# A change to a kernel

A Trainium2 kernel in raw Bass. Each change is traced through the code before it is run; then its result is given, and at the end why.

## The inputs

From the reference program:

~~~python
D_MODEL = 1024
BATCH = 1
SEQ = 256
DEPTH = 2
N_A_LAYERS = DEPTH // 2
N_B_LAYERS = DEPTH - N_A_LAYERS
CHUNK = 128
A_EXPAND = 2
A_WIDTH = A_EXPAND * D_MODEL
A_GROUPS = 16
A_GROUP_DIM = A_WIDTH // A_GROUPS
HEAD_DIM = 64
N_Q_HEADS = D_MODEL // HEAD_DIM
N_KV_HEADS = max(1, N_Q_HEADS // 8)
Q_PER_KV = N_Q_HEADS // N_KV_HEADS
B_WIDTH = N_Q_HEADS * HEAD_DIM
KV_WIDTH = N_KV_HEADS * HEAD_DIM
WINDOW = 128
ROPE_THETA = 10000.0
EPS = 1e-5
N_MIXERS = 2
N_RET_LAYERS = (DEPTH + 1) // 2
N_MLA_LAYERS = DEPTH // 2
DN_ALPHA = (2.0 * DEPTH) ** 0.25
DN_BETA = (8.0 * DEPTH) ** -0.25
LN_EPS = 1e-5
ROPE_BASE = 10000.0
RET_HEADS = 4
RET_DK = D_MODEL // RET_HEADS
RET_DV = 2 * RET_DK
RET_HK = RET_HEADS * RET_DK
RET_HV = RET_HEADS * RET_DV
RET_IN = 2 * RET_HK + 2 * RET_HV
RET_CHUNK = 128
MLA_HEADS = 8
MLA_NOPE = 128
MLA_ROPE = 64
MLA_VDIM = 128
MLA_Q_RANK = 384
MLA_KV_RANK = 256
MLA_IN = MLA_Q_RANK + MLA_KV_RANK + MLA_ROPE
MLA_QBLOCK = 128
PEER_HEADS = 8
def setup_inputs(seed=0):
    out = dict(first_inputs(seed))
    for name, value in second_inputs(seed + 1).items():
        if name != "x":
            out[name + "_2"] = value
    return out
def setup_inputs(seed=0):
    import zlib
    import numpy as np
    out = dict(_drawn_inputs(seed))
    spreads = {}
    factors = {'a_norm_g': 5.345,
     'a_ln_g': 8.0,
     'a_ln_b': 8.0,
     'a_bs': 8.0,
     'kv_norm_g': 8.0,
     'b_kv': 4.573,
     'b_norm_g': 8.0,
     'b_bq': 8.0,
     'b_sinks': 3.894,
     'ret_gn_g_2': 8.0,
     'ret_gn_b_2': 8.0,
     'mla_q_norm_2': 8.0,
     'mla_kv_norm_2': 8.0,
     'peer_u_2': 2.94}
    for name, (base, spread) in spreads.items():
        noise = np.random.default_rng([zlib.crc32(name.encode()), seed]).standard_normal(out[name].shape)
        drawn = base * np.exp(spread * noise) if base else spread * noise
        out[name] = __import__('jax').numpy.asarray(drawn.astype(out[name].dtype))
    for name, factor in factors.items():
        out[name] = (out[name] * factor).astype(out[name].dtype)
    return out
~~~

## The kernel

This version passes the check below. Parts that the changes do not touch are left out, as marked.

~~~python
from contextlib import ExitStack
import numpy as np
import concourse.bass as bass
from concourse import mybir
P = 128
T = 256
NB = T // P
D = 1024
DC = D // P
W_A = 2048
RING = 2
SPLIT = 4
GATED = 28
# ... lines 14 to 19 left out
PK_H, NKEYS, TOPK = 8, 128, 16
# ... lines 21 to 45 left out
def attention_stages(name):
    return [(f"{name}_{kind}{k}", 1) for kind, k in attention_order(name)]
X_STAGES = [
# ... lines 49 to 56 left out
def first_index(stages):
    at, out = 0, {}
    for name, n in stages:
        out[name] = at
        at += n
    return out, at
SLAB0, N_SLABS = first_index(SLAB_STAGES)
X0, _ = first_index(X_STAGES)
# ... lines 65 to 72 left out
def tiles_before(slab):
    return sum(1 for name, count in SLAB_STAGES for n in range(count)
               if gives_tile(name, n) and SLAB0[name] + n < slab and (SLAB0[name] + n) % 4 == slab % 4)
# ... lines 76 to 82 left out
def build(nc, h_kept, slabs, x_in, cols_in, rows_in, ws_in, keys_in, pos_row, pos_col, rope_in, diff_in, out):
    f32, u32, i32 = mybir.dt.float32, mybir.dt.uint32, mybir.dt.int32
    f32r = mybir.dt.float32r
    ALU, ACT, AX = mybir.AluOpType, mybir.ActivationFunctionType, mybir.AxisListType
    ctx = ExitStack()
    with ctx:
        def sb(name, shape, dt=f32):
            return ctx.enter_context(nc.sbuf_tensor(name, shape, dt))
        made = {}
        def sem(name):
            if name not in made:
                made[name] = ctx.enter_context(nc.semaphore(name))
            return made[name]
        def twin(name, shape, dt, other):
            return nc.alloc_sbuf_tensor_at(name, shape, dt, offset=other)
        def here():
            return (nc.sbuf_base + 31) // 32 * 32
        big_at = here()
        big = sb("big", [P, NKEYS * T])
# ... lines 102 to 109 stand in the diff
        ident = sb("ident", [P, P])
        iota = sb("iota", [P, P])
        picksT = sb("picksT", [P, 3, T])
        cols = sb("cols", [P, N_COLS])
        rope_row = sb("rope_row", [P, NB, 2, 32])
        st = sb("st", [P, 8, 6])
        mv = sb("mv", [P, 8, 2])
        rstd = sb("rstd", [P, 8])
        mx = sb("mx", [P, 32])
        negm = sb("negm", [P, 32])
# ... lines 120 to 126 stand in the diff
                return a
            names = "abcd"[:len(shape)]
            return a.rearrange(f"p ({' '.join(names)}) -> p {' '.join(names)}",
                               **dict(zip(names[1:], shape[1:])))
        def area(off, *shape):
            return shaped(big[:, off:off + int(np.prod(shape))], shape)
        def area_r(name, off, *shape):
            return shaped(twin(name, [P, int(np.prod(shape))], f32r, big_at + 4 * off)[:, :], shape)
        def col(name, i):
            return cols[:, COL0[name] + i:COL0[name] + i + 1]
        def bc(ap, axis, n):
            shape = list(ap.shape)
            shape.insert(axis, n)
# ... lines 140 to 150 left out
        hKV_hi = area_r("hKV_hi", 26624, DC, T)
        hKV_lo = area_r("hKV_lo", 17152, DC, T)
# ... lines 153 to 164 left out
        B_qT = area(5888, DC, T)
# ... lines 166 to 170 left out
        B_gT = area(21248, DC, T)
        B_yT = area(23296, DC, T)
        B_yh = area_r("B_yh", 0, DC, T)
        B_yl = area_r("B_yl", 2048, DC, T)
# ... lines 175 to 205 left out
        M_oTh = area_r("M_oTh", 21248, DC, T)
        M_oTl = area_r("M_oTl", 25856, DC, T)
# ... lines 208 to 211 left out
        K_eq = area(28672, PK_H, TOPK, TOPK)
        keysT = area(28672, 16, NKEYS)
        K_top = area(30720, 16, TOPK)
        K_iu = area(30976, 16, TOPK).bitcast(u32)
        K_if = area(31232, 16, TOPK)
        K_ts = area(31488, PK_H, TOPK)
        K_pu = area(31616, PK_H, TOPK).bitcast(u32)
        K_au = area(31744, PK_H, TOPK).bitcast(u32)
        K_af = area(31872, PK_H, TOPK)
        K_sum = mx[:, 0:PK_H]
        K_ungated = big[:, GATED * 512:]
        assert GATED * 512 <= 22528 and GROUPS == 2 * 32 and GATED + 32 <= 64
# ... lines 224 to 229 stand in the diff
        slab_loaded = [[sem(f"slab_loaded{i}_{half}") for half in range(2)] for i in range(RING)]
        hi_ready = sem("hi_ready")
        split_ready = sem("split_ready")
        half_done = sem("half_done")
        g_free = [sem(f"g_free{i}") for i in range(4)]
        x_full = sem("x_full")
        x_free = [sem(f"x_free{i}") for i in range(4)]
        dve_step, act_step, pool_step = sem("dve_step"), sem("act_step"), sem("pool_step")
        block = ctx.enter_context(nc.Block())
        def fours(eng, n):
            if n % 4 or n < 8:
                for j in range(n):
                    yield j, j
            else:
                with eng.Fori(0, n // 4) as it:
                    for j in range(4):
                        yield j, it * 4 + j
        def at(n, size):
            return bass.ds(n * size, size) if not isinstance(n, int) else slice(n * size, (n + 1) * size)
# ... lines 249 to 251 left out
        def x_tile(eng, stage, i):
            x = X0[stage] + i
            eng.wait_ge(x_full, x + 1)
            return X[x % 4], x_free[x % 4]
        def x_read(eng, stage, i=None):
            tiles = range(max(0, XTILES[stage] - 4), XTILES[stage]) if i is None else [i]
            for k in tiles:
                x = X0[stage] + k
                eng.wait_ge(x_free[x % 4], x // 4 + 1)
        def g_tile(eng, stage, j, n):
            s = SLAB0[stage] + j
            eng.wait_ge(half_done, n * 2 + 2 * (SLAB0[stage] + 1))
            return G[s % 4], g_free[s % 4]
        def w_tile(eng, stage, g, b):
# ... lines 266 to 268 left out
            else:
                eng.wait_ge(half_done, 2 * (SLAB0[stage] + WIDE[stage] * (g + 1)))
            return G[s % 4], g_free[s % 4]
        def g_read(eng, stage):
            for n in range(max(0, SLABS[stage] - 4), SLABS[stage]):
                if gives_tile(stage, n):
                    s = SLAB0[stage] + n
                    eng.wait_ge(g_free[s % 4], tiles_before(s) + 1)
# ... lines 277 to 281 left out
        def _(sp):
# ... lines 283 to 289 left out
            with sp.Fori(1, N_SLABS // RING) as it:
                for j in range(RING):
                    for half in range(2):
                        sp.wait_ge(split_ready, it * (2 * RING) + (2 * (j - RING) + half + 1))
                        load(j, half, slabs[bass.ds(it * RING + j, 1)].rearrange("a p n -> (a p) n"))
# ... lines 295 to 304 left out
        def _(pe):
            def rounds(n):
# ... lines 307 to 309 left out
                else:
                    with pe.Fori(0, n // 4) as it:
                        for j in range(4):
                            yield j, it
            def half_ready(s, r, half):
                pe.wait_ge(split_ready, r * 8 + (2 * s + half + 1))
                return 2 * (s % 2) + half
            def bank_free(s, r):
                before = tiles_before(s)
                if before or not isinstance(r, int) or r:
                    pe.wait_ge(g_free[s % 4], r + before)
            def triple(out, stationary, moving, start, stop):
                (a_hi, a_lo), (b_hi, b_lo) = stationary, moving
                nc.tensor.matmul(out, a_hi, b_hi, start=start, stop=False, skip_group_check=True)
                nc.tensor.matmul(out, a_hi, b_lo, start=False, stop=False, skip_group_check=True)
                return nc.tensor.matmul(out, a_lo, b_hi, start=False, stop=stop, skip_group_check=True)
            def wide_half(stage, g, p, half, src, blocks):
                q = 2 * ((SLAB0[stage] + g * WIDE[stage] + p) % 2) + half
                for i in range(2):
                    c = 4 * p + 2 * half + i
                    for b in blocks:
                        last = triple(G[wide_slab(stage, g, b) % 4][:, :],
                                      [x[:, c, b * P:(b + 1) * P] for x in src],
                                      [x[:, q, i * 512:(i + 1) * 512] for x in (w_hi, w_lo)],
                                      c == 0, c == 4 * WIDE[stage] - 1)
                return last
            def project_wide(stage, src, ready=None, first=0):
                per, groups = WIDE[stage], SLABS[stage] // WIDE[stage]
                def inputs_ready(g, p, half):
                    half_ready(SLAB0[stage] + g * per + p, 0, half)
                    if ready is not None:
                        pe.wait_ge(ready, 2 * p + half + 1)
                for g in range(first, groups):
# ... lines 343 to 345 left out
                    for p in range(per - 2 if tail else per):
                        for half in range(2):
                            inputs_ready(g, p, half)
                            wide_half(stage, g, p, half, src, range(NB)).then_inc(half_done, 1)
                    if tail:
# ... lines 351 to 355 left out
                        for p in (per - 2, per - 1):
                            for half in range(2):
                                wide_half(stage, g, p, half, src, [1]).then_inc(half_done, 1)
            def lead_wide(stage, src, transpose_second, second_ready):
                bank_free(wide_slab(stage, 0, 0), 0)
                for p in range(2):
                    for half in range(2):
                        half_ready(SLAB0[stage] + p, 0, half)
# ... lines 364 to 368 left out
                for p in range(2):
                    for half in range(2):
                        wide_half(stage, 0, p, half, src, [1]).then_inc(half_done, 1)
            def project_slab(s, r, src, k, rows):
                hi, lo = src
                bank_free(s, r)
                bank = G[s % 4]
                for half in range(2):
                    q = half_ready(s, r, half)
                    kh = (k + 1) // 2
                    for i in range(kh if half == 0 else k - kh):
                        c = half * kh + i
                        for a in range(2):
                            act = [x[:, c, a * P:(a + 1) * P] if rows else x[:, c, :] for x in src]
                            w = [x[:, q, i * 256:(i + 1) * 256] if rows else x[:, q, i * 256 + a * P:i * 256 + (a + 1) * P]
                                 for x in (w_hi, w_lo)]
                            last = triple(bank[:, a * T:(a + 1) * T], act if rows else w, w if rows else act,
                                          c == 0 and a == 0, c == k - 1)
                    last.then_inc(half_done, 1)
            def row_block(s, src, b, half):
                q = 2 * (s % 2) + half
                for i in range(4):
                    c = 4 * half + i
                    last = triple(G[s % 4][:, b * T:(b + 1) * T], [x[:, c, b * P:(b + 1) * P] for x in src],
                                  [x[:, q, i * 256:(i + 1) * 256] for x in (w_hi, w_lo)],
                                  c == 0 and b == 0, c == DC - 1)
                return last
            def lead_rows(stage, src, transpose_second, second_ready):
                for s in (SLAB0[stage], SLAB0[stage] + 1):
                    bank_free(s, 0)
                    for half in range(2):
                        half_ready(s, 0, half)
                        row_block(s, src, 0, half)
                    if s == SLAB0[stage]:
                        transpose_second()
                second_ready()
# ... lines 405 to 410 stand in the diff
                    project_slab(s0 + j, r, src, k, rows)
            def project_rows(stage, src, k):
                project(stage, src, k, True)
            def project_cols(stage, src, k):
                project(stage, src, k, False)
            def x_begin(stage, i):
                x = X0[stage] + i
                if x >= 4:
                    pe.wait_ge(x_free[x % 4], x // 4)
                return X[x % 4]
            def transpose_rows(stage, src, chunks=DC, tiles=None):
                for i in range(XTILES[stage]) if tiles is None else tiles:
                    tile = x_begin(stage, i)
# ... lines 424 to 440 left out
            def attention(name, scores, transposes, values):
                for kind, k in attention_order(name):
                    stage = f"{name}_{kind}{k}"
# ... lines 444 to 458 left out
            hT = (hT_hi, hT_lo)
# ... lines 460 to 463 left out
            lead_wide("a_v", hT, lambda: transpose_block("a_tr", xs, "xs_a", 1), lambda: block_taken("a_tr", 1))
            project_wide("a_v", hT, first=1)
            project_cols("a_u", hT, DC)
# ... lines 467 to 476 left out
            project_cols("a_g", hT, DC)
# ... lines 478 to 480 left out
            lead_wide("b_q", hT, lambda: transpose_block("b_tr", xs, "xs_b", 1), lambda: pe.wait_ge(sem("b_rest"), 4))
            project_wide("b_q", hT, first=1)
            x_read(pe, "b_tr")
            project_rows("b_kv", (hKV_hi, hKV_lo), DC)
            project_cols("b_g", hT, DC)
# ... lines 486 to 526 left out
            lead_wide("r_v", hT, lambda: transpose_block("r_tr", h, "h_b", 1), lambda: block_taken("r_tr", 1))
            project_wide("r_v", hT, first=1)
            project_cols("r_qk", hT, DC)
            project_slab(SLAB0["r_g"], 0, hT, DC, False)
# ... lines 531 to 548 left out
            for n in (1, 2):
                project_slab(SLAB0["r_g"] + n, 0, hT, DC, False)
            for n in range(3, 8):
                project_slab(SLAB0["r_g"] + n, 0, hT, DC, False)
# ... lines 553 to 556 left out
            def experts(l):
# ... lines 558 to 560 left out
                project_cols(f"pq{l}", hT, DC)
# ... lines 562 to 564 left out
                    tile = x_begin(f"p_s{l}", i)
                    for a in range(4):
                        hc = 4 * (i % 4) + a
                        last = nc.tensor.matmul(tile[:, a * P:(a + 1) * P], K_q[:, hc, (i // 4) * P:(i // 4 + 1) * P],
                                                keysT[:, hc, :], start=True, stop=True)
                    last.then_inc(x_full, 1)
                project(f"u{l}", hT, DC, False, count=GATED)
                for b in range(NB):
                    pe.wait_ge(sem(f"picks{l}"), b + 1)
                    tile = x_begin(f"p_kt{l}", b)
                    for a in range(3):
                        last = nc.tensor.transpose(tile[:, a * P:(a + 1) * P], picks[:, b, a, :], ident[:, :])
                    last.then_inc(x_full, 1)
# ... lines 578 to 584 stand in the diff
                            pe.wait_ge(sem(f"hot1_{l}"), it * 8 + (2 * j + g + 1))
                            pe.wait_ge(sem(f"hot2_{l}"), it * 8 + (2 * j + g + 1))
                            for q in range(4):
                                last = nc.tensor.matmul(X[gate_bank(l, g)][:, q * P:(q + 1) * P], hot[:, 1, g, q, :],
# ... lines 589 to 595 stand in the diff
                def v_tile(j, a, i, start, stop):
                    b, d = i // 2, i % 2
                    act = [x[:, (2 * j + a) % 4, b * P:(b + 1) * P] for x in hT]
                    w = [x[:, 2 * ((s0 + j) % 2) + a, d * 512:(d + 1) * 512] for x in (w_hi, w_lo)]
                    return triple(X[(y0 + i) % 4][:, :], act, w, start, stop)
                def v_slab(j, r, first):
                    for a in range(2):
                        half_ready(s0 + j, r, a)
                        pe.wait_ge(sem(f"gated_split{l}"), r * 8 + (2 * j + a + 1))
                        for i in range(4):
                            last = v_tile(j, a, i, first and a == 0, False)
                        last.then_inc(half_done, 1)
                for j in range(4):
                    v_slab(j, 0, j == 0)
                with pe.Fori(1, 15) as it:
                    for j in range(4):
                        v_slab(j, it, False)
                for j in range(2):
                    v_slab(j, 15, False)
                for b in range(NB):
                    for j, a in ((2, 0), (2, 1), (3, 0), (3, 1)):
                        final = (j, a) == (3, 1)
                        if b == 0:
                            half_ready(s0 + j, 15, a)
# ... lines 620 to 624 left out
                        if b == 1 and not final:
                            last.then_inc(half_done, 1)
                pe.wait_ge(x_full, y0 + 4)
                pe.sem_inc(half_done, 1)
# ... lines 629 to 631 left out
            lead_rows("m_in", hT, lambda: transpose_block("m_tr", h, "h_ffn0", 1), lambda: block_taken("m_tr", 1))
            project_slab(SLAB0["m_in"] + 2, 0, hT, DC, True)
# ... lines 634 to 642 left out
            def half_used(stage, i):
                pe.wait_ge(x_full, X0[stage] + i + 1)
                pe.sem_inc(half_done, 1)
            for j in range(SLABS["m_q"]):
                for half in range(2):
                    q = half_ready(SLAB0["m_q"] + j, 0, half)
                    stage, i = ("m_qr", half) if j == 0 else ("m_qn", 2 * (j - 1) + half)
                    tile = x_begin(stage, i)
                    for c in range(3):
                        for a in range(2):
                            o = tile[:, a * T:(a + 1) * T]
                            if j == 0:
                                last = triple(o, [x[:, c, a * P:(a + 1) * P] for x in cT],
                                              [x[:, q, c * T:(c + 1) * T] for x in (w_hi, w_lo)],
                                              c == 0 and a == 0, c == 2)
                            else:
                                last = triple(o, [x[:, q, c * T + a * P:c * T + (a + 1) * P] for x in (w_hi, w_lo)],
# ... lines 660 to 662 left out
            for j in range(SLABS["m_kv"]):
                for half in range(2):
                    q = half_ready(SLAB0["m_kv"] + j, 0, half)
                    for a in range(2):
                        i = 4 * j + 2 * half + a
                        tile = x_begin("m_kv", i)
                        for c in range(2):
                            w0 = (2 * a + c) * T
                            k_w = [x[:, q, w0:w0 + P] for x in (w_hi, w_lo)]
                            v_w = [x[:, q, w0 + P:w0 + T] for x in (w_hi, w_lo)]
# ... lines 673 to 707 left out
        def _(act):
# ... lines 709 to 721 left out
            def split_half(s, half, r=0):
# ... lines 723 to 725 left out
                if n >= 0:
                    act.wait_ge(half_done, r * 8 + (n + 1))
                nc.scalar.activation(w_hi[:, 2 * j + half, :], ring[j][:, half * 1024:(half + 1) * 1024],
# ... lines 729 to 732 left out
            def slabs_of(stage, first=0, count=None):
                count = SLABS[stage] if count is None else count
                s0 = SLAB0[stage] + first
                if count % 4 or count < 8:
                    for j in range(count):
                        yield j, first + j
                        if s0 + j + RING < N_SLABS:
                            split(s0 + j + RING)
                else:
                    with act.Fori(0, count // 4) as it:
                        for j in range(4):
                            yield j, it * 4 + (first + j)
                            split(s0 + j + RING, it)
            def only_split(stage, first=0, count=None):
                for _ in slabs_of(stage, first, count):
# ... lines 748 to 754 left out
            def round_block(stage, to, b, g=None, done=None, after=None):
                for i in range(2):
                    tile, _ = x_tile(act, stage, 2 * b + i)
# ... lines 758 to 767 left out
            def seam(stage, name, following, first=None):
                s0 = SLAB0[following] if following else None
                only_split(stage, SLABS[stage] // 4 * 4 - 4 if stage[0] == "v" else 0,
                           2 if stage[0] == "v" else SLABS[stage] - 2)
                if following:
                    split_half(s0, 0)
                root_block(name, 0)
                if following:
                    split_half(s0, 1)
                    split_half(s0 + 1, 0)
                    split_half(s0 + 1, 1)
# ... lines 779 to 781 left out
            def round_T(stage, to, scale=None, tiles=4):
                for i in range(tiles):
                    tile, _ = x_tile(act, stage, i)
# ... lines 785 to 796 left out
            def take_cols(stage, dst, func=ACT.Copy, every=1, first=0, count=None):
                for j, n in slabs_of(stage, first, count):
                    if j % every == 0:
                        tile, free = g_tile(act, stage, (first + j) % 4, n)
                        nc.scalar.activation(flat(dst)[:, at(n, 512)], tile[:, :], func).then_inc(free, 1)
# ... lines 802 to 816 left out
            def take_rows(stage, dst, every=1):
                for j, n in slabs_of(stage):
                    if j % every == 0:
                        tile, free = g_tile(act, stage, j, n)
                        nc.scalar.activation(dst[:, :, at(n, 256)], tile[:, :].rearrange("p (b n) -> p b n", b=NB),
                                             ACT.Copy).then_inc(free, 1)
            def attention(name, sinks, from_psum=None, round_to=None):
                for kind, k in attention_order(name):
                    stage = f"{name}_{kind}{k}"
# ... lines 826 to 842 left out
                    elif round_to is not None:
                        tile, _ = x_tile(act, stage, 0)
# ... lines 845 to 851 left out
            round_block("a_tr", hT_hi, 0, "a_g")
            split_half(1, 0)
            split_half(1, 1)
            round_block("a_tr", hT_hi, 1, "a_g")
# ... lines 856 to 879 left out
            for i in range(8):
                s = SLAB0["a_g"] + i
                act.wait_ge(half_done, 2 * (s + 1))
                nc.scalar.activation(G[s % 4][:, :], G[s % 4][:, :], ACT.Silu).then_inc(sem("a_silu"), 1)
                split(s + RING)
                act.wait_ge(sem("a_times"), i + 1)
                nc.scalar.activation(flat(A_yh[:, 2 * i:2 * i + 2, :]), G[s % 4][:, :], ACT.Copy
                                     ).then_inc(sem("a_rounded"), 1)
            def keep_residual(b):
                for g in range(2):
                    s = wide_slab("a_out", g, b)
                    act.wait_ge(sem("xs_b"), 2 * b + g + 1)
                    nc.scalar.activation(h[:, b, g * 512:(g + 1) * 512], G[s % 4][:, :], ACT.Copy).then_inc(g_free[s % 4], 1)
            seam("a_out", "b", "b_q", lambda: (keep_residual(0), round_block("b_tr", hT_hi, 0, "b_g")))
            keep_residual(1)
            round_block("b_tr", hT_hi, 1, "b_g")
# ... lines 896 to 908 left out
            seam("b_out", "fin", "r_v", lambda: round_block("r_tr", hT_hi, 0))
            round_block("r_tr", hT_hi, 1)
# ... lines 911 to 924 left out
            for n in range(3, 8):
                take_cols("r_g", R_g, ACT.Silu, first=n, count=1)
                for i in (2 * n - 6, 2 * n - 5) if n < 6 else (n,):
                    act.wait_ge(sem("r_times"), i + 1)
                    x = X0["r_yt"] + i
                    nc.scalar.activation(flat(R_yh[:, 2 * i:2 * i + 2, :]), X[x % 4][:, :], ACT.Copy
                                         ).then_inc(sem("r_rounded"), 1)
            seam("r_out", "mix0", "pq0", lambda: round_block("p_tr0", hT_hi, 0))
            def experts(l):
                round_block(f"p_tr{l}", hT_hi, 1)
# ... lines 935 to 942 left out
                def gelus(first, count):
                    for j, n in slabs_of(f"u{l}", first, count):
                        tile, free = g_tile(act, f"u{l}", j, n)
                        nc.scalar.activation(big[:, at(n, 512)], tile[:, :], ACT.Gelu).then_inc(free, 1)
                gelus(0, 12)
                for b, slabs_until in enumerate((24, GATED)):
                    act.wait_ge(sem(f"top{l}"), b + 1)
                    nc.scalar.activation(picks[:, b, 2, :], picks[:, b, 2, :], ACT.Exp).then_inc(sem(f"gates{l}"), 1)
                    gelus(12 if b == 0 else 24, slabs_until - (12 if b == 0 else 24))
                x_read(act, f"p_kt{l}")
                act.wait_ge(sem(f"h_kept{l}"), 16)
                w0 = X0[f"p_w{l}"]
                def hot1(g, group):
                    act.wait_ge(x_full, group + (w0 - 1))
                    for q in range(3):
                        last = nc.scalar.activation(hot[:, 0, g, q, :], iota[:, :], ACT.Abs,
                                                    bias=picksT[:, 0, bass.ds(group * 4 + q, 1)], scale=-1.0)
                    last.then_inc(sem(f"distance{l}"), 1)
                    act.wait_ge(sem(f"distance{l}"), group + 1)
# ... lines 962 to 969 stand in the diff
                        hot1(0, it * 8 + 2 * j)
                        hot1(1, it * 8 + (2 * j + 1))
                        gelu_in_place(j, it * 4 + (GATED + j))
                        split(s0 + j + RING, it)
                act.wait_ge(x_full, w0 + GROUPS)
                act.dma_start(h[:, :, :], h_kept.rearrange("(b p) d -> p b d", p=P)).then_inc(sem(f"h_back{l}"), 16)
                for n in range(GATED + 32, 64):
                    if n == 63:
                        act.wait_ge(half_done, 2 * SLAB0[f"v{l}"] - 1)
                        x_read(act, f"p_w{l}")
                        for j in range(4):
                            nc.scalar.activation(hT_hi[:, j, :], big[:, at(j, T)], ACT.Copy).then_inc(sem(f"gated_hi{l}"), 1)
                    gelu_in_place(n % 4, n)
# ... lines 983 to 987 left out
                if l == 0:
                    seam("v0", "ffn0", "m_in", lambda: round_block("m_tr", hT_hi, 0))
# ... lines 990 to 992 left out
            round_block("m_tr", hT_hi, 1)
# ... lines 994 to 1015 left out
            seam("m_out", "mix1", "pq1", lambda: round_block("p_tr1", hT_hi, 0))
            experts(1)
        @block.vector
        def _(dve):
            taken = [0]
            def link(ins):
                taken[0] += 1
                ins.then_inc(dve_step, 1)
                dve.wait_ge(dve_step, taken[0])
            V = nc.vector
            def stats(name, rows, centered, gathered=None, middle=None):
# ... lines 1027 to 1041 left out
                if centered:
                    V.tensor_scalar(rstd[:, 0:n], mv[:, 0:n, 1], EPS, None, ALU.add).then_inc(sem(f"var_{name}"), 1)
                else:
                    link(V.tensor_tensor(rstd[:, 0:n], mv[:, 0:n, 0], mv[:, 0:n, 0], ALU.mult))
                    V.scalar_tensor_tensor(rstd[:, 0:n], rstd[:, 0:n], EPS, mv[:, 0:n, 1], ALU.add,
                                           ALU.add).then_inc(sem(f"var_{name}"), 1)
# ... lines 1048 to 1051 left out
            def variance(name, b, centered):
                link(V.bn_aggr(mv[:, b, :], st[:, 2 * b:2 * b + 2, :].rearrange("p a b -> p (a b)")))
                mean, var, r = mv[:, b, 0:1], mv[:, b, 1:2], rstd[:, b:b + 1]
                if centered:
                    V.tensor_scalar(r, var, EPS, None, ALU.add).then_inc(sem(f"var_{name}"), 1)
                else:
                    link(V.tensor_scalar(r, mean, mean, EPS, ALU.mult, ALU.add))
                    V.tensor_scalar(r, r, var, None, ALU.add).then_inc(sem(f"var_{name}"), 1)
# ... lines 1060 to 1064 left out
            def norm_block(name, tiles, w, b, between=None):
# ... lines 1066 to 1068 left out
                for g, (tile, _) in enumerate(tiles):
# ... lines 1070 to 1073 left out
                for g, (tile, free) in enumerate(tiles):
                    V.scalar_tensor_tensor(half_row(h, b, g), tile, rstd[:, b:b + 1], w[:, 1, g * 512:(g + 1) * 512],
                                           ALU.mult, ALU.add).then_inc(sem(f"h_{name}"), 1)
                    dve.wait_ge(sem(f"h_{name}"), 2 * b + g + 1)
                    dve.sem_inc(free, 1)
# ... lines 1079 to 1112 left out
            def rotate(x, n, table, tmp, done):
# ... lines 1114 to 1123 left out
                V.tensor_tensor(x2, t[2], t[3], ALU.add).then_inc(done, 1)
            def attention(name, sinks, prepare, take_values):
                def maximum(k):
                    s, row = units[name][k]
                    m = slice(row, row + s.shape[1])
                    link(V.tensor_reduce(mx[:, m], prepare(k), AX.X, ALU.max))
# ... lines 1130 to 1136 left out
                def normalize(k):
                    s, row = units[name][k]
                    m = slice(row, row + s.shape[1])
                    if sinks:
                        dve.wait_ge(sem(f"exp_{name}"), k + 1)
                        link(V.tensor_tensor(rsum[:, m], rsum[:, m], esink[:, m], ALU.add))
# ... lines 1143 to 1157 left out
            hT = (hT_hi, hT_lo)
# ... lines 1159 to 1169 left out
            for b in range(NB):
                rest_block("a_tr", *hT, b, "a_g")
# ... lines 1172 to 1178 left out
            link(V.tensor_scalar(R_a[:, 1, :], R_a[:, 0, :], 1.0 / (2 * np.pi), 12582912.0, ALU.mult, ALU.add))
            link(V.tensor_scalar(R_a[:, 1, :], R_a[:, 1, :], 12582912.0, None, ALU.subtract))
            src = 0
            for part in (6.28125, 0.0019350051879882812, 3.019916050561733e-07):
                link(V.scalar_tensor_tensor(R_a[:, 2, :], R_a[:, 1, :], -part, R_a[:, src, :], ALU.mult, ALU.add))
                src = 2
            link(V.tensor_scalar(R_a[:, 3, :], R_a[:, 2, :], np.pi / 2, None, ALU.add))
            link(V.tensor_scalar(R_a[:, 1, :], R_a[:, 3, :], np.pi, -2 * np.pi, ALU.is_gt, ALU.mult))
            link(V.tensor_tensor(R_a[:, 3, :], R_a[:, 3, :], R_a[:, 1, :], ALU.add))
# ... lines 1188 to 1190 left out
            V.tensor_scalar(R_lg[:, 1, :], R_lg[:, 0, :], -1.0, 1.0, ALU.mult, ALU.add).then_inc(sem("one_minus"), 1)
            dve.wait_ge(sem("one_minus"), 1)
            link(V.tensor_scalar(R_lg[:, 3, :], R_lg[:, 1, :], -1.0, None, ALU.add))
            link(V.tensor_scalar(R_lg[:, 4, :], R_lg[:, 3, :], 0.0, None, ALU.is_equal))
            link(V.tensor_tensor(R_lg[:, 3, :], R_lg[:, 3, :], R_lg[:, 4, :], ALU.add))
# ... lines 1196 to 1198 left out
            link(V.tensor_tensor(R_lg[:, 5, :], R_lg[:, 5, :], R_lg[:, 4, :], ALU.add))
# ... lines 1200 to 1212 left out
            for b in range(NB):
                last = V.tensor_tensor(A_v[:, b, :], A_v[:, b, :], A_lnb, ALU.add)
            last.then_inc(sem("vn_ready"), 1)
            g_read(dve, "a_u")
            for i in range(8):
                tile, free = x_tile(dve, "a_sv", i)
                y = A_y[:, 2 * i:2 * i + 2, :].rearrange("p a (b t) -> p a b t", b=NB)
                V.tensor_tensor(y, tile[:, :].rearrange("p (a b t) -> p a b t", a=2, b=NB),
                                bc(A_bs[:, 2 * i:2 * i + 2, :], 2, NB), ALU.add).then_inc(free, 1)
# ... lines 1222 to 1225 left out
            for i in range(8):
# ... lines 1227 to 1229 left out
                V.tensor_tensor(G[s % 4][:, :], G[s % 4][:, :], flat(A_y[:, two, :]), ALU.mult).then_inc(sem("a_times"), 1)
                dve.wait_ge(sem("a_rounded"), i + 1)
                V.tensor_tensor(flat(A_yl[:, two, :]), G[s % 4][:, :], flat(A_yh[:, two, :]), ALU.subtract
                                ).then_inc(sem("a_y_ready"), 1)
                dve.wait_ge(sem("a_y_ready"), i + 1)
                dve.sem_inc(g_free[s % 4], 1)
            def add_part(stage, alpha, g, b):
                tile, free = w_tile(dve, stage, g, b)
                link(V.scalar_tensor_tensor(tile[:, :], half_row(h, b, g), alpha, tile[:, :], ALU.mult, ALU.add))
# ... lines 1239 to 1242 left out
            def normed(tiles, b):
                for g, (tile, _) in enumerate(tiles):
# ... lines 1245 to 1252 left out
            rest_block("b_tr", *hT, 0, "b_g", done="b_rest")
            inverse_root("b", 1)
            normed(tiles, 1)
            rest_block("b_tr", *hT, 1, "b_g", done="b_rest")
# ... lines 1257 to 1260 left out
            for i in range(4):
# ... lines 1262 to 1264 left out
                link(V.tensor_tensor(part, tile[:, :], B_bq[:, g * 512:(g + 1) * 512], ALU.add))
                dve.sem_inc(free, 1)
# ... lines 1267 to 1269 left out
            tile, free = g_tile(dve, "b_kv", 0, 0)
            V.tensor_tensor(B_kv, tile[:, :].rearrange("p (b n) -> p b n", b=NB), bc(B_bkv, 1, NB),
                            ALU.add).then_inc(free, 1)
# ... lines 1273 to 1284 left out
            def b_masked(k):
                s, _ = units["b"][k]
                n, keys = s.shape[1:]
                tile, free = x_tile(dve, f"b_s{k}", 0)
                V.scalar_tensor_tensor(s, tile[:, :].rearrange("p (a k) -> p a k", a=n), DH ** -0.5,
                                       bc(B_mask[:, T - keys:], 1, n), ALU.mult, ALU.add).then_inc(free, 1)
# ... lines 1291 to 1302 left out
            def final_norm(tiles, b):
                inverse_root("fin", b)
                for g, (tile, free) in enumerate(tiles):
# ... lines 1306 to 1308 left out
                    dve.sem_inc(free, 1)
# ... lines 1310 to 1316 left out
            rest_block("r_tr", *hT, 0)
            final_norm(tiles, 1)
            rest_block("r_tr", *hT, 1)
            dve.wait_ge(sem("diff_loaded"), 16)
            for i in range(RET_H):
                link(V.tensor_scalar(R_D[:, i, :], R_diff[:, 0, :], R_lg[:, 5, i:i + 1], None, ALU.mult))
                V.scalar_tensor_tensor(R_D[:, i, :], R_diff[:, 1, :], R_lg[:, 5, 4 + i:5 + i], R_D[:, i, :], ALU.mult,
                                       ALU.add).then_inc(sem("decay_arg"), 1)
            dve.wait_ge(sem("rotary_ready"), 1)
            for i in range(8):
                tile, free = g_tile(dve, "r_qk", i, i)
# ... lines 1328 to 1332 left out
                dve.wait_ge(free, tiles_before(s) + 1)
                V.tensor_tensor(R_qk[:, 2 * i, :], R_tmp[:, 0, 0:T], R_tmp[:, 1, T:], ALU.subtract)
                link(V.tensor_tensor(R_qk[:, 2 * i + 1, :], R_tmp[:, 0, T:], R_tmp[:, 1, 0:T], ALU.add))
            dve.sem_inc(sem("r_qk_ready"), 8)
# ... lines 1337 to 1346 left out
            V.tensor_scalar(rstd[:, 0:8], mv[:, 0:8, 1], EPS, None, ALU.add).then_inc(sem("var_gn"), 1)
# ... lines 1348 to 1352 left out
            def r_rest(i):
                x, two = X0["r_yt"] + i, slice(2 * i, 2 * i + 2)
                dve.wait_ge(sem("r_rounded"), i + 1)
                V.tensor_tensor(flat(R_yl[:, two, :]), X[x % 4][:, :], flat(R_yh[:, two, :]), ALU.subtract
                                ).then_inc(sem("r_y_ready"), 1)
                dve.wait_ge(sem("r_y_ready"), i + 1)
                dve.sem_inc(x_free[x % 4], 1)
            for i in range(8):
                s = SLAB0["r_g"] + i
                tile, free = x_tile(dve, "r_yt", i)
                for a in range(2):
                    c, half = 2 * i + a, tile[:, a * T:(a + 1) * T]
                    last = V.tensor_scalar(half, half, col("gn_g", c), col("gn_b", c), ALU.mult, ALU.add)
                link(last)
                dve.wait_ge(g_free[s % 4], tiles_before(s) + 1)
# ... lines 1368 to 1389 left out
            def experts(l):
                for b in range(NB):
                    rest_block(f"p_tr{l}", *hT, b)
                for b in range(NB):
# ... lines 1394 to 1398 left out
                    link(V.tensor_tensor(K_cand.rearrange("p n (a b) -> p n a b", a=16), bc(tops[:, :, 0, :], 3, 16),
                                         bc(tops[:, :, 1, :], 2, 16), ALU.add))
# ... lines 1401 to 1403 left out
                    for c, (op, amount) in enumerate([(ALU.logical_shift_right, 4), (ALU.bitwise_and, 15)]):
# ... lines 1405 to 1408 left out
                        link(V.tensor_reduce(picks[:, b, c, :].rearrange("p (n k) -> p n k", k=TOPK), K_eq, AX.X, ALU.add))
# ... lines 1410 to 1413 left out
                for b in range(NB):
                    gate = picks[:, b, 2, :].rearrange("p (n k) -> p n k", k=TOPK)
                    dve.wait_ge(sem(f"gates{l}"), b + 1)
                    link(V.tensor_reduce(K_sum, gate, AX.X, ALU.add))
# ... lines 1418 to 1428 left out
                for n in range(GATED - 4, GATED):
                    s = SLAB0[f"u{l}"] + n
                    dve.wait_ge(g_free[s % 4], tiles_before(s) + 1)
                dve.wait_ge(sem(f"h_kept{l}"), 16)
                w0 = X0[f"p_w{l}"]
                experts_by_token = big[:, :].rearrange("p (i t) -> p i t", t=T)
                counting = X[(w0 + 2) % 4][:, 0:P]
                link(V.tensor_copy(counting, iota[:, :]))
                def hot2(g, group):
                    dve.wait_ge(x_full, group + (w0 - 1))
                    V.tensor_scalar(hot[:, 0, g, 3, :], counting, picksT[:, 0, bass.ds(group * 4 + 3, 1)], None,
                                    ALU.is_equal)
                    for q in range(4):
                        t = bass.ds(group * 4 + q, 1)
# ... lines 1443 to 1454 stand in the diff
                    t = bass.ds(it * 32 + 4 * (2 * j + g), 4)
                    V.tensor_tensor(experts_by_token[:, :, t], X[gate_bank(l, g)][:, :].rearrange("p (q i) -> p i q", q=4),
                                    experts_by_token[:, :, t], ALU.mult).then_inc(x_free[x % 4], 1)
                with dve.Fori(0, 8) as it:
# ... lines 1459 to 1478 stand in the diff
                    V.tensor_copy(hT_hi[:, j, :], x).then_inc(sem(f"gated_hi{l}"), 1)
                    dve.wait_ge(sem(f"gated_hi{l}"), key + 1)
                    V.tensor_tensor(hT_lo[:, j, :], x, hT_hi[:, j, :], ALU.subtract).then_inc(sem(f"gated_split{l}"), 1)
                def rest_of_weights(j, it):
                    slot = (s0 + j // 2) % RING
                    dve.wait_ge(hi_ready, it * 4 + (2 * s0 + j + 1))
                    V.tensor_tensor(w_lo[:, 2 * slot + j % 2, :], ring[slot][:, (j % 2) * 1024:(j % 2 + 1) * 1024],
                                    w_hi[:, 2 * slot + j % 2, :], ALU.subtract).then_inc(split_ready, 1)
                dve.wait_ge(split_ready, 2 * (s0 + RING))
                with dve.Fori(1, 32) as it:
                    for j in range(4):
                        dve.wait_ge(half_done, it * 4 + (2 * s0 + j - 3))
                        gated(j, it * 4 + j)
                        rest_of_weights(j, it)
                dve.wait_ge(sem(f"h_back{l}"), 16)
                dve.wait_ge(sem("lnw_loaded"), 16 * (5 if l == 0 else 9))
                def add_experts(b):
                    tiles = []
                    for d in range(2):
                        tile, free = x_tile(dve, f"p_y{l}", 2 * b + d)
                        link(V.scalar_tensor_tensor(tile[:, :], half_row(h, b, d), ALPHA, tile[:, :], ALU.mult, ALU.add))
# ... lines 1500 to 1504 left out
                norm_block(f"ffn{l}", add_experts(1), ffn_w, 1,
                           (lambda: rest_block("m_tr", *hT, 0)) if l == 0 else None)
            experts(0)
            rest_block("m_tr", *hT, 1)
# ... lines 1509 to 1523 left out
            for i in range(2):
                tile, free = x_tile(dve, "m_qr", i)
                link(V.tensor_copy(M_qr[:, :, i * 256:(i + 1) * 256], tile[:, :].rearrange("p (b n) -> p b n", b=NB)))
                dve.sem_inc(free, 1)
# ... lines 1528 to 1536 left out
            def m_unit(k):
                tile, _ = x_tile(dve, f"m_s{k}", 0)
# ... lines 1539 to 1546 left out
        def _(pool):
            taken = [0]
            def link(ins):
                taken[0] += 1
                ins.then_inc(pool_step, 1)
                pool.wait_ge(pool_step, taken[0])
# ... lines 1553 to 1558 left out
            def split(first, last):
                def one(s, r):
                    j = s % 2
                    for half in range(2):
                        pool.wait_ge(hi_ready, r * 8 + (2 * s + half + 1))
                        Q.tensor_tensor(w_lo[:, 2 * j + half, :], ring[j][:, half * 1024:(half + 1) * 1024],
                                        w_hi[:, 2 * j + half, :], ALU.subtract).then_inc(split_ready, 1)
                n = (last - first) // 4
                if n > 1:
                    with pool.Fori(0, n) as it:
                        for j in range(4):
                            one(first + j, it)
# ... lines 1571 to 1584 left out
            pool.wait_ge(half_done, 2 * SLAB0["b_q"])
# ... lines 1586 to 1592 left out
            pool.wait_ge(half_done, 2 * SLAB0["m_in"])
# ... lines 1594 to 1598 left out
def kernel(**inputs):
# ... lines 1600 to 1603 left out
    def halves(s):
        n, _, k, width = s.shape
# ... lines 1606 to 1610 left out
    def slabs_of(w):
        k, n = w.shape
        chunks = min(DC, k // P)
# ... lines 1614 to 1675 left out
    rows = np.concatenate([row_parts[name].ravel() for name, _ in ROWS])[None, :]
# ... lines 1677 to 1697 left out
~~~

## The check

Each version is built for the chip and then run in the instruction-level simulator with its race detector on. The run must end, and the outputs must be finite and agree with the reference within bounds. A version can fail by a data race, a semaphore race, a deadlock, NaN or inf, wrong values, a read of memory that it has not written, or a refusal by the build. The simulator fills memory that was never written with NaN and refuses most reads of bytes that still belong to an earlier tile.

## Change 1, to the kernel above

~~~diff
--- before.py
+++ after.py
@@ -102,8 +102,8 @@
         ring = [sb(f"ring{i}", [P, 2048]) for i in range(RING)]
         w_hi = sb("w_hi", [P, SPLIT, 1024], f32r)
         w_lo = sb("w_lo", [P, SPLIT, 1024], f32r)
-        hT_hi = sb("hT_hi", [P, DC, T], f32r)
-        hT_lo = sb("hT_lo", [P, DC, T], f32r)
+        hT_both = sb("hT_both", [P, DC, 2, T], f32r)
+        hT_hi, hT_lo = hT_both[:, :, 0, :], hT_both[:, :, 1, :]
         h_at = here()
         h = sb("h", [P, NB, D])
         hot = twin("hot", [P, 2, 2, 4, NKEYS], f32, h_at)
@@ -120,7 +120,8 @@
         rsum = sb("rsum", [P, 32])
         esink = sb("esink", [P, 32])
         rden = sb("rden", [P, 32])
-        G = [ctx.enter_context(nc.psum_tensor(f"G{i}", [P, 512], f32)) for i in range(4)]
+        GG = [ctx.enter_context(nc.psum_tensor(f"GG{i}", [P, 2, 512], f32)) for i in range(2)]
+        G = [GG[1][:, 1, :], GG[0][:, 0, :], GG[0][:, 1, :], GG[1][:, 0, :]]
         X = [ctx.enter_context(nc.psum_tensor(f"X{i}", [P, 512], f32)) for i in range(4)]
         def shaped(a, shape):
             if len(shape) == 1:
@@ -224,6 +225,8 @@
         picks = picksT[:, :, :].rearrange("p a t -> p (a t)").rearrange("p (b a k) -> p b a k", b=NB, a=3)
         def gate_bank(l, g):
             return (X0[f"p_w{l}"] + g) % 4
+        def gelu_bank(l, j, n):
+            return GG[(j + 1) % 2][:, 0, :] if isinstance(n, int) and n == 63 else X[(X0[f"p_w{l}"] + 3) % 4][:, :]
         units = {"b": [(B_s0[:, 4 * i:4 * i + 4, :], 4 * i) for i in range(4)]
                       + [(B_s1[:, 2 * i:2 * i + 2, :], 16 + 2 * i) for i in range(8)],
                  "m": [(M_s[:, 2 * i:2 * i + 2, :], 2 * i) for i in range(MLA_H)]}
@@ -405,6 +408,20 @@
                 for s in (SLAB0[stage], SLAB0[stage] + 1):
                     for half in range(2):
                         row_block(s, src, 1, half).then_inc(half_done, 1)
+            def project_pair(s, r, bank):
+                before = s - 2
+                pe.wait_ge(g_free[before % 4], r + (tiles_before(before) + 1))
+                for half in range(2):
+                    q = half_ready(s, r, half)
+                    for i in range(4):
+                        c = 4 * half + i
+                        for a in range(2):
+                            w = [x[:, q, i * 256 + a * P:i * 256 + (a + 1) * P] for x in (w_hi, w_lo)]
+                            nc.tensor.matmul(bank[:, a, :], w[0], hT_both[:, c, :, :].rearrange("p s t -> p (s t)"),
+                                             start=c == 0, stop=False, skip_group_check=True)
+                            last = nc.tensor.matmul(bank[:, a, 0:T], w[1], hT_hi[:, c, :], start=False,
+                                                    stop=c == DC - 1, skip_group_check=True)
+                    last.then_inc(half_done, 1)
             def project(stage, src, k, rows, count=None):
                 s0, n = SLAB0[stage], SLABS[stage] if count is None else count
                 for j, r in rounds(n):
@@ -578,7 +595,7 @@
                 s0, w0 = SLAB0[f"u{l}"] + GATED, X0[f"p_w{l}"]
                 with pe.Fori(0, 8) as it:
                     for j in range(4):
-                        project_slab(s0 + j, it, hT, DC, False)
+                        project_pair(s0 + j, it, GG[j % 2])
                         for g in range(2):
                             x = w0 + 2 * j + g
                             pe.wait_ge(x_free[(x - 2) % 4], it * 2 + ((x - 2) // 4 + 1))
@@ -589,7 +606,7 @@
                                                         hot[:, 0, g, q, :], start=True, stop=True)
                             last.then_inc(x_full, 1)
                 for n in range(GATED + 32, 64):
-                    project_slab(SLAB0[f"u{l}"] + n, 0, hT, DC, False)
+                    project_pair(SLAB0[f"u{l}"] + n, 0, GG[n % 2])
                 s0, y0 = SLAB0[f"v{l}"], X0[f"p_y{l}"]
                 for i in range(4):
                     pe.wait_ge(x_free[(y0 + i) % 4], (y0 + i) // 4)
@@ -962,8 +979,9 @@
                     nc.scalar.activation(hot[:, 0, g, 0:3, :], hot[:, 0, g, 0:3, :], ACT.Relu, bias=1.0,
                                          scale=-1.0).then_inc(sem(f"hot1_{l}"), 1)
                 def gelu_in_place(j, n):
-                    tile, _ = g_tile(act, f"u{l}", j, n)
-                    nc.scalar.activation(tile[:, :], tile[:, :], ACT.Gelu).then_inc(sem(f"gelu{l}"), 1)
+                    act.wait_ge(sem(f"summed{l}"), n + (1 - GATED))
+                    total = gelu_bank(l, j, n)
+                    nc.scalar.activation(total, total, ACT.Gelu).then_inc(sem(f"gelu{l}"), 1)
                 s0 = SLAB0[f"u{l}"] + GATED
                 with act.Fori(0, 8) as it:
                     for j in range(4):
@@ -1443,12 +1461,19 @@
                         last = V.tensor_scalar(hot[:, 1, g, q, :], counting, picksT[:, 1, t], picksT[:, 2, t],
                                                ALU.is_equal, ALU.mult)
                     last.then_inc(sem(f"hot2_{l}"), 1)
-                def times_gelu(j, n, r):
+                def add_cross(j, n, r):
                     s = SLAB0[f"u{l}"] + GATED + j
+                    dve.wait_ge(half_done, n * 2 + 2 * (SLAB0[f"u{l}"] + 1))
+                    V.tensor_reduce(gelu_bank(l, j, n).rearrange("p (a t) -> p a t", a=2),
+                                    GG[j % 2][:, :, :].rearrange("p a (s t) -> p a t s", s=2), AX.X, ALU.add
+                                    ).then_inc(sem(f"summed{l}"), 1)
+                    dve.wait_ge(sem(f"summed{l}"), n + (1 - GATED))
+                    dve.sem_inc(g_free[s % 4], 1)
+                def times_gelu(j, n):
                     dve.wait_ge(sem(f"gelu{l}"), n + (1 - GATED))
-                    V.tensor_tensor(big[:, at(n, 512)], G[s % 4][:, :], big[:, at(n, 512)], ALU.mult
-                                    ).then_inc(g_free[s % 4], 1)
-                    dve.wait_ge(g_free[s % 4], r + (tiles_before(s) + 1))
+                    V.tensor_tensor(big[:, at(n, 512)], gelu_bank(l, j, n), big[:, at(n, 512)], ALU.mult
+                                    ).then_inc(sem(f"times{l}"), 1)
+                    dve.wait_ge(sem(f"times{l}"), n + (1 - GATED))
                 def times_gates(j, g, it):
                     x = w0 + 2 * j + g
                     dve.wait_ge(x_full, it * 8 + (x + 1))
@@ -1459,20 +1484,23 @@
                     for j in range(4):
                         for g in range(2):
                             hot2(g, it * 8 + (2 * j + g))
+                        add_cross(j, it * 4 + (GATED + j), it)
                         for g in range(2):
                             x = w0 + 2 * j + g - 2
                             dve.wait_ge(x_free[x % 4], it * 2 + (x // 4 + 1))
-                        times_gelu(j, it * 4 + (GATED + j), it)
+                        times_gelu(j, it * 4 + (GATED + j))
                         for g in range(2):
                             times_gates(j, g, it)
                 x_read(dve, f"p_w{l}")
                 for j in range(63 - GATED - 32):
-                    times_gelu(j, GATED + 32 + j, 8)
+                    add_cross(j, GATED + 32 + j, 8)
+                    times_gelu(j, GATED + 32 + j)
                 for key in range(4):
                     dve.wait_ge(sem(f"gated_hi{l}"), key + 1)
                     V.tensor_tensor(hT_lo[:, key, :], big[:, at(key, T)], hT_hi[:, key, :], ALU.subtract
                                     ).then_inc(sem(f"gated_split{l}"), 1)
-                times_gelu(63 - GATED - 32, 63, 8)
+                add_cross(63 - GATED - 32, 63, 8)
+                times_gelu(63 - GATED - 32, 63)
                 s0 = SLAB0[f"v{l}"]
                 def gated(j, key):
                     x = big[:, at(key, T)]
~~~

### Trace

1. Hunks, in order.
 (a) `hT_hi`/`hT_lo` become views `[:, :, 0, :]` and `[:, :, 1, :]` of one `hT_both [P, 8, 2, 256]` f32r tensor.
 (b) Four one-bank G tensors become `GG[0]`, `GG[1]` of `[P,2,512]`; G[1], G[2] are GG[0]'s banks, G[3], G[0] are GG[1]'s.
 (c) `gelu_bank` names X bank `(w0+3)%4`, or `GG[(j+1)%2][:, 0, :]` for n = 63.
 (d) `project_pair` is added on PE: two banks per slab, wait on `g_free` of slab s-2.
 (e), (f) The looped and tail u slabs 28 to 63 use it.
 (g) ACT's gelu waits on `summed` and works in `gelu_bank`.
 (h) DVE gets `add_cross` (increments `summed`, `g_free`), and `times_gelu` signals `times`.
 (i) The DVE loop and tail call `add_cross` first.

2. Space and views. `hT_both` is 8*2*256*4 = 16384 bytes per partition, equal to two tensors of 8192, so `h_at` does not move. PSUM is 2*4 KiB + 4*2 KiB = 16 KiB, all eight banks. Printed users index `x[:, c, ...]` or `hT_hi[:, j, :]`, legal on a stepped view. Lines 758-767, where `round_block` writes, are left out.

3. Arithmetic. For each c and a, the first matmul puts w_hi·hi in columns 0:256 and w_hi·lo in 256:512; the moving operand `"p s t -> p (s t)"` is contiguous, 512 columns, exactly one bank. The second adds w_lo·hi to 0:256. These are the three products of `triple`. Does `start=c == 0` for both values of a destroy anything? Each a is its own bank, and the Trainium skill's PSUM page limits `first_mm` clearing to the addressed bank. The first matmul covers all 512 columns, so every column overwrites at c = 0 and accumulates afterwards. Columns 256:512 never see `stop=True`; the same page says `last_mm` has no observable effect, and `skip_group_check=True` is passed.

4. `add_cross` operands. Input is `"p a (s t) -> p a t s"`, shape [128,2,256,2], reduced over s; output [128,2,256], fp32 in PSUM. There is one PSUM tensor input and a 4-byte output, both legal. K_eq is reduced with three free dimensions as well. Output order a, t matches `big[:, at(n,512)]`, as before.

5. First entry to the pair banks. Are both banks empty when slab s0 starts? The total before u is in left-out lines, but shapes can be counted: a stages 8+8+8+8, b 4+1+4+4, r 8+8+8+8, pq 8 give 85, so s0 = 113, residue 1 (tentative). Slabs s0-4, s0-3 then sit in G[1], G[2] = GG[0], and s0-2, s0-1 in G[3], G[0] = GG[1]. For j = 0 PE waits for s0-2 to be freed; ACT's `gelus` frees s0-4 and s0-3 earlier on its FIFO queue. For j = 1 it waits for s0-1, covering s0-2. Layer 1 adds 64+64+3+3+2+4+8 = 148 slabs, again residue 1. Residue 0 would work too: GG[0] would hold s0-3, s0-2, and GG[1] would hold s0-4, s0-1.

6. Steady reuse. it = 0, j = 2 waits `g_free` for slab s0 at `tiles_before(s0)+1`, which `dve.sem_inc(g_free[s % 4], 1)` supplies after the `summed` wait. it = 1, j = 0 has before = s0-2 and r = 1, value `tiles_before(s0-2)+2`: the free of s0+2. Middle trip it = 4, j = 3 waits for the fifth loop free at residue s0+1. Tail n = 60, r = 0: before is n = 58, counted directly. n = 63 waits for 61. Each slab still frees once, so later counts are unchanged. Parity agrees: PE uses `GG[n % 2]`, and DVE's tail j = n-60 has the same parity.

7. Gelu bank in the loop. Gate matmuls use banks w0 and w0+1 modulo 4, `counting` uses w0+2, so w0+3 is disjoint. First trip, n = 28: `half_done` at 2*(SLAB0+29), then `summed` = 1; ACT waits 28+1-28 = 1, raises `gelu` to 1; DVE waits 1, multiplies, raises `times` to 1 and waits for it. Only then can `add_cross` for n = 29 overwrite the bank. Last value is 36 for n = 63. No two engines meet in that bank.

8. Who held bank w0+3 before? If p_w follows p_kt directly, it is p_kt's last tile. Its evacuation is in left-out lines. PE finished that transpose before the slab whose `half_done` DVE awaits. `hot2` reads the evacuated `picksT`, so the kernel already needs an order from the copy to DVE; which lines give it is not printed.

9. Could the new order lock up? PE at j runs pair j, then gates j; ACT runs both hot1 calls, gelu j, split j+2; DVE runs both hot2 calls, `add_cross` j, gelu product, gate product. Pair j needs `add_cross` j-2 and weights split at j-2. Gates j need hot1/hot2 j and the products of gates j-1, all earlier. Gelu j needs only pair j through `add_cross` j. Split j+2 needs slab j consumed, which gelu j already implies. No cycle.

10. Tail and handover to v. PE's v matmuls write all four X banks, while x_free does not count the gelu bank. Is n = 62 still in it? `v_slab` first waits `gated_split` at 1, raised by DVE after `times_gelu` for 62 has waited on `times`. That closes it. For n = 63, `add_cross` reads GG[1] and writes GG[0][:, 0, :]; slab 62's reduction has finished and PE writes only X during v. ACT calls `gelu_in_place(3, 63)`, the same bank as DVE.

11. Overwriting hT chunks 0 to 3 at n = 63 waits for `2 * SLAB0[v] - 1`, slab 63's first half; `project_pair` uses c = 0..3 in that half. The combined moving read touches only its own c, so writes to both views are safe. The second half reads c = 4..7.

12. Later G users: m_in's `bank_free` counts slabs rather than the last pair, but hT for m_in comes from ACT and DVE after all of v, beyond the n = 63 product.

13. No fault found. The riskiest access is the gelu in X bank w0+3 before v reuses it, closed by `pe.wait_ge(sem(f"gated_split{l}"), r * 8 + (2 * j + a + 1))`. Residual risk lies in the left-out users of hT and in the p_kt copy. The forecast is a pass.

Verdict before the run: it passes the check (chance of passing: 85 in 100).

### Result

The version passed the check. It also gave the right result on a Trainium2 chip.

## Why change 1 passed

A near version failed with a data race:

~~~text
RaceCondition: Single-core race (core 0)
READ(big) without proper synchronization with prior op WRITE(big) which is DVE instruction #824, but this READ is only synchronized with DVE instructions through #823.
Prior Instruction I-10661 : DVE TensorTensor out=[dt.float32@big_set:R[DVE_tmp_10666][[32768, 128], [1, 512]]] in=[dt.float32@X2_set:[[512, 128], [1, 512]], dt.float32@big_set:R[DVE_tmp_10666][[32768, 128], [1, 512]]] op=AluOpType.mult  update:S[dve_step]++1
[cut]
~~~

From that version to this one:

~~~diff
--- before.py
+++ after.py
@@ -1472,5 +1472,7 @@
                 def times_gelu(j, n):
                     dve.wait_ge(sem(f"gelu{l}"), n + (1 - GATED))
-                    link(V.tensor_tensor(big[:, at(n, 512)], gelu_bank(l, j, n), big[:, at(n, 512)], ALU.mult))
+                    V.tensor_tensor(big[:, at(n, 512)], gelu_bank(l, j, n), big[:, at(n, 512)], ALU.mult
+                                    ).then_inc(sem(f"times{l}"), 1)
+                    dve.wait_ge(sem(f"times{l}"), n + (1 - GATED))
                 def times_gates(j, g, it):
                     x = w0 + 2 * j + g
~~~

The easiest place to break is in `big`. `times_gelu` writes the 512 columns of slab n. `times_gates`, next on the same engine, reads and rewrites `experts_by_token[:, :, t]`: four tokens of every expert, so it crosses that slab. The rule is the Trainium skill's VectorE page: DRAIN does not make a same-engine read-after-write safe.

The line that orders them is `dve.wait_ge(sem(f"times{l}"), n + (1 - GATED))`. In the loop n holds the loop register, and in the tail it is a constant, so the value rises from 1 to 36, once per product.

The near version used `link`. Its `taken[0] += 1` runs only as Python emits the code. The four calls in the body of `dve.Fori(0, 8)` get four fixed wait values, T+1 to T+4, while `dve_step` rises four per trip. From the second trip the semaphore already stands at T+4 or more, so each wait passes before its own product ends. The message fits: the unsynchronized write is a DVE TensorTensor mult into `big` at a register offset, with `update:S[dve_step]++1`, and the read is ordered only through #823, not #824. The reader is not named; likely it is `times_gates`. The kernel before the change waited on `g_free` with `r` in the value. The near version on a chip: not run.

The trace in hindsight. The forecast was right. Step 7 decided it: `times` is raised and waited for at n - 27, ending at 36. It used that wait only for reuse of the gelu bank and never tested the read of `big` by `times_gates`, which the near version shows to be the sharper risk. Recounting gives the same 85, 113 and 148 slabs and the same `g_free` values. Step 8 rested on left-out lines for the p_kt copy, step 2 on the left-out `round_block`, and step 5 partly on left-out counts; the simulator pass shows no checked fault there.

To carry over. When a completion signal moves inside a runtime loop, check that the waited value contains the loop register; a Python-side counter such as `link`'s goes stale from the second trip, and same-engine order on VectorE does not cover the read that follows.
